# A change to a kernel

A Trainium2 kernel in Tile. Each change is traced through the code before it is run; then its result is given, and at the end why.

## The inputs

From the reference program:

~~~python
D_MODEL = 2048
BATCH = 1
SEQ = 256
DEPTH = 2
N_MEM = 256
N_MIXERS = 2
N_DIFF_LAYERS = (DEPTH + 1) // 2
N_MLA_LAYERS = DEPTH // 2
ROPE_THETA = 500000.0
Q_BLOCK = 128
EPS = 1e-6
DA_HEAD_DIM = 128
DA_HEADS = D_MODEL // (2 * DA_HEAD_DIM)
DA_ROT = DA_HEAD_DIM // 4
MLA_NOPE = 128
MLA_ROPE = 64
MLA_V = 128
MLA_HEADS = D_MODEL // MLA_V
MLA_Q_LORA = D_MODEL // 4
MLA_KV_LORA = D_MODEL // 4
CA_HEADS = 4
CA_HEAD_DIM = 128
D_FF = 4 * D_MODEL
kernel_name = "hybrid_diffattn_mla_memxattn_sqrelu"
_drawn_inputs = setup_inputs
def setup_inputs(seed: int = 0) -> dict:
    key = jax.random.key(seed)
    ks = jax.random.split(key, 22)
    D = D_MODEL
    return {
        "x": _normal(ks[0], (BATCH, SEQ, D), 1.0),
        "mem": _normal(ks[1], (BATCH, N_MEM, D), 1.0),
        "positions": jnp.broadcast_to(jnp.arange(SEQ, dtype=jnp.int32), (BATCH, SEQ)),
        "attn_norm": _gain(ks[2], (DEPTH, D)),
        "cross_norm": _gain(ks[3], (DEPTH, D)),
        "mlp_norm": _gain(ks[4], (DEPTH, D)),
        "mem_norm": _gain(ks[5], (D,)),
        "final_norm": _gain(ks[6], (D,)),
        "da_wqkv": _normal(ks[7], (N_DIFF_LAYERS, D, 3 * D), D ** -0.5),
        "da_lambda": _normal(ks[8], (N_DIFF_LAYERS, 4, DA_HEAD_DIM), 0.1),
        "da_subln": _gain(ks[9], (N_DIFF_LAYERS, 2 * DA_HEAD_DIM)),
        "da_wo": _normal(ks[10], (N_DIFF_LAYERS, D, D), D ** -0.5),
        "mla_wdown": _normal(ks[11], (N_MLA_LAYERS, D, MLA_Q_LORA + MLA_KV_LORA + MLA_ROPE), D ** -0.5),
        "mla_q_norm": _gain(ks[12], (N_MLA_LAYERS, MLA_Q_LORA)),
        "mla_kv_norm": _gain(ks[13], (N_MLA_LAYERS, MLA_KV_LORA)),
        "mla_wuq": _normal(ks[14], (N_MLA_LAYERS, MLA_Q_LORA, MLA_HEADS * (MLA_NOPE + MLA_ROPE)), MLA_Q_LORA ** -0.5),
        "mla_wukv": _normal(ks[15], (N_MLA_LAYERS, MLA_KV_LORA, MLA_HEADS * (MLA_NOPE + MLA_V)), MLA_KV_LORA ** -0.5),
        "mla_wo": _normal(ks[16], (N_MLA_LAYERS, MLA_HEADS * MLA_V, D), (MLA_HEADS * MLA_V) ** -0.5),
        "ca_wq": _normal(ks[17], (DEPTH, D, CA_HEADS * CA_HEAD_DIM), D ** -0.5),
        "ca_wkv": _normal(ks[18], (DEPTH, D, 2 * CA_HEADS * CA_HEAD_DIM), D ** -0.5),
        "ca_wo": _normal(ks[19], (DEPTH, CA_HEADS * CA_HEAD_DIM, D), (CA_HEADS * CA_HEAD_DIM) ** -0.5),
        "mlp_wup": _normal(ks[20], (DEPTH, D, D_FF), D ** -0.5),
        "mlp_wdown": _normal(ks[21], (DEPTH, D_FF, D), D_FF ** -0.5),
    }
def setup_inputs(seed=0):
    import zlib
    import numpy as np
    out = dict(_drawn_inputs(seed))
    spreads = {}
    factors = {'cross_norm': 8.0,
     'mlp_norm': 2.703,
     'mem_norm': 8.0,
     'final_norm': 2.789,
     'da_subln': 3.83,
     'mla_q_norm': 8.0,
     'mla_kv_norm': 8.0}
    for name, (base, spread) in spreads.items():
        noise = np.random.default_rng([zlib.crc32(name.encode()), seed]).standard_normal(out[name].shape)
        drawn = base * np.exp(spread * noise) if base else spread * noise
        out[name] = __import__('jax').numpy.asarray(drawn.astype(out[name].dtype))
    for name, factor in factors.items():
        out[name] = (out[name] * factor).astype(out[name].dtype)
    return out
~~~

## The kernel

This version passes the check below. Parts that the changes do not touch are left out, as marked.

~~~python
import math
from contextlib import ExitStack
import numpy as np
import concourse.bass as bass
import concourse.tile as tile
from concourse import mybir
from concourse._compat import with_exitstack
F32 = mybir.dt.float32
F32R = mybir.dt.float32r
I32 = mybir.dt.int32
AF = mybir.ActivationFunctionType
ALU = mybir.AluOpType
AX = mybir.AxisListType
P = 128
D = 2048
S = 256
NT = 2
# ... lines 18 to 27 stand in the diff
SC_DA = 1.0 / math.sqrt(128)
SC_MLA = 1.0 / math.sqrt(192)
SC_CA = 1.0 / math.sqrt(128)
DA_ROT, MLA_ROPE = 32, 64
NF = DA_ROT // 2 + MLA_ROPE // 2
G_ATTN, G_CROSS, G_MLP, G_MEM, G_Q, G_KV, G_SUB, NG = 0, 32, 64, 96, 112, 116, 120, 122
C_ID, C_MASK, C_FREQ, NC_ = 0, 128, 256, 256 + NF
@with_exitstack
def trunk(ctx, tc, x, xT, mem, memT, positions, gcols, gfinal, lam_vecs, consts, W, out):
    nc = tc.nc
    def pool(name, bufs, space=None):
        kw = {"space": space} if space else {}
        return ctx.enter_context(tc.tile_pool(name=name, bufs=bufs, **kw))
    keep = pool("keep", 1)
    wraw = pool("wraw", RAWS)
    whalf = pool("whalf", 4)
    units = pool("units", 12)
    work = pool("work", 2)
    small = pool("small", 3)
    banks = pool("banks", 8, bass.MemoryType.PSUM)
    serial = [0]
    def nm(s):
        serial[0] += 1
        return f"{s}_{serial[0]}"
    def unit():
        return units.tile([P, 2, 4, S], F32R, tag="unit", name=nm("unit"))
    def bank(tag="ax"):
        return banks.tile([P, CH], F32, tag="bank", name=nm(tag))
    clock = [0.0]
    side = []
    free_banks = [4]
    class Task:
        def __init__(self, gen):
            self.gen = gen
            self.done = False
            self.waits = None
            self.ready = clock[0]
            self.serial = serial[0]
            side.append(self)
            self.step()
        def step(self):
            try:
                d = next(self.gen)
            except StopIteration:
                self.done = True
                side.remove(self)
# ... lines 74 to 83 left out
                self.waits = None
                self.ready = clock[0]
            return self.ready
    def pump():
        while True:
            now = [t for t in side if t.due() <= clock[0]]
            if not now:
                return
            min(now, key=lambda t: (t.ready, t.serial)).step()
    def need(tasks):
        for task in tasks:
            while not task.done:
                nxt = min(side, key=lambda t: (t.due(), t.serial))
                clock[0] = max(clock[0], nxt.due())
                nxt.step()
    class Held:
        def __init__(self, tile):
            self.tile = tile
            self.tasks = []
        def run(self, gen):
            self.tasks.append(Task(gen))
            return self
        def get(self, half, kk, t):
            return self.tile[:, half, kk, t * P : (t + 1) * P]
        def __getitem__(self, i):
            return self.tile[i]
    def side_bank():
        while not free_banks[0]:
            yield 0.5
        free_banks[0] -= 1
        return bank()
    def give_back():
        free_banks[0] += 1
    def mmul(o, stationary, moving, start, stop, alone=True):
        n = 1
        for d in moving.shape[1:]:
            n *= d
        clock[0] += max(0.11, n / 2400 + 0.0133)
        return nc.tensor.matmul(o, stationary, moving, start=start, stop=stop, skip_group_check=not alone)
    def flip(o, src):
        clock[0] += 0.109
        nc.tensor.transpose(o, src, ident)
    def f32(ap):
        return ap.bitcast(F32)
    def load(dst, src, queue=None):
        tc.keep_in_program_order((queue or nc.sync).dma_start(dst, src))
# ... lines 130 to 135 stand in the diff
        raw = raw_tile()
        n = 4 * width
        m = n // loads
        for i in range(loads):
            load(raw[:, i * m : (i + 1) * m], src[:, i * m : (i + 1) * m], queue)
        return halves_of(raw, n, pieces)
    class split_pieces:
# ... lines 143 to 148 stand in the diff
            if at == 0:
# ... lines 150 to 156 stand in the diff
        split = split_pieces(raw, n, pieces)
        for _ in range(pieces):
            split.next()
        return split.halves
    plan = []
    ready = []
    begun = []
    AHEAD = 4
    def fill():
        while len(ready) < AHEAD and plan:
            job = plan.pop(0)
            if callable(job) and job not in begun:
                job.begin()
            if plan and callable(plan[0]):
                begun.append(plan[0])
                plan[0].begin()
            if callable(job):
                ready.append(job())
            else:
                name, i, width = job
                ready.append(split_weights(W[name][i, :, : 4 * width], width))
    taken = [0]
    hooks = {}
    def take():
        fill()
        got = ready.pop(0)
        fill()
        taken[0] += 1
        if taken[0] in hooks:
            for hook in hooks[taken[0]]:
                hook()
        return got
    def unit_part(o, a, h, hi, lo, t, first, last):
        width = o.shape[-1]
        for k in range(2):
            kk = 2 * h + k
            ah, al = a.get(0, kk, t), a.get(1, kk, t)
            wh = hi[:, k * width : (k + 1) * width]
            wl = lo[:, k * width : (k + 1) * width]
            mmul(o, ah, wh, first and kk == 0, False)
            mmul(o, ah, wl, False, False)
            mmul(o, al, wh, False, last and kk == 3)
        pump()
    def matmul_chunk(acts, width=CH, turns=False):
        ps = [bank("mm") for _ in range(NT)]
        n = len(acts)
        def part(u, h, hi, lo, t):
# ... lines 204 to 206 left out
        for u in range(n - 2 if turns else n):
            for h, (hi, lo) in enumerate(take()):
                ready_unit(u)
                for t in range(NT):
                    part(u, h, hi, lo, t)
        if turns:
# ... lines 213 to 215 left out
            for t in range(NT):
                for p in parts:
                    part(*p, t)
        return ps
    def chunk_T(acts, dst):
        ps = [bank("mm") for _ in range(2)]
# ... lines 222 to 236 left out
                pump()
        def task():
            for p in range(2):
                pair_T(dst, p, ps[p])
            yield T_TURN
        dst.run(task())
    def pair_T(dst, p, ps):
        hi = dst[:, 0, 2 * p : 2 * p + 2, :]
        src = ps.rearrange("p (h q) -> p h q", h=2)
        nc.scalar.copy(hi, src)
        nc.vector.tensor_tensor(dst[:, 1, 2 * p : 2 * p + 2, :], src, f32(hi), ALU.subtract)
    def mm3(o, sh, sl, mh, ml, start, stop):
        mmul(o, sh, mh, start, False)
        mmul(o, sh, ml, False, False)
        mmul(o, sl, mh, False, stop)
    const = work.tile([P, NC_], F32, tag="ev", name="const", padded_shape=[P, CH], bufs=EVS)
    g = keep.tile([P, NG], F32, name="g")
    pos = keep.tile([P, NT], I32, name="pos")
    lamv = work.tile([P, 4, P], F32, tag="ev", name="lamv", bufs=EVS)
    xs = [keep.tile([P, D], F32, name=f"x{t}") for t in range(NT)]
    identr = keep.tile([P, P], F32R, name="identr")
    ident = f32(identr)
    maskr = keep.tile([P, P], F32R, name="maskr")
    mhalf = keep.tile([P, 1], F32, name="mhalf")
    nc.vector.memset(mhalf, -0.5)
    def split(dst, t, src):
        n = src.shape[1]
        hi = dst[:, 0, :n, t * P : (t + 1) * P]
        nc.scalar.copy(hi, src)
        nc.vector.tensor_tensor(dst[:, 1, :n, t * P : (t + 1) * P], src, f32(hi), ALU.subtract)
    def scaled(src, cols):
        tmp = work.tile([P, 4, P], F32, tag="ev", name=nm("xg"), bufs=EVS)
        nc.vector.tensor_tensor(tmp, src, cols.unsqueeze(2).broadcast_to([P, 4, P]), ALU.mult)
        return tmp
    def transpose4(src, pt):
        for k in range(4):
            flip(pt[:, k * P : (k + 1) * P], src[:, k * P : (k + 1) * P])
        return pt.rearrange("p (k t) -> p k t", k=4)
    def given_unit(src, u, gcol, pieces=None):
        dst = Held(unit())
        rows = raw_tile().rearrange("p (k t) -> p k t", t=S)
        for k, n in ((0, 1), (1, 1), (2, 2)) if pieces else ((0, 2), (2, 2)):
            load(rows[:, k : k + n], src[:, 4 * u + k : 4 * u + k + n, :])
            if pieces and k == 0:
                load(g, gcols)
            for i in range(k, k + n):
# ... lines 283 to 293 stand in the diff
        nc.vector.tensor_scalar(r[:, :n], ss, 1.0 / count, EPS, ALU.mult, ALU.add)
        nc.gpsimd.tensor_tensor(r[:, :n], r[:, :n], mhalf.broadcast_to([P, n]), ALU.pow)
        return r
    def row_norm(ss, count):
        tot = small.tile([P, 1], F32, tag="tot", name=nm("tot"))
        nc.vector.tensor_reduce(tot, ss, AX.X, ALU.add)
        return rsqrt_mean(tot, 1, count)
    def times(r, c, keep_name):
        o = small.tile([P, 1], F32, tag="times", name=nm(keep_name))
        nc.vector.tensor_scalar(o, r, c, None, ALU.mult)
        return o
    class Stream:
        def __init__(self, gcol):
            self.gcol = gcol
            self.units = {}
            self.ss = [small.tile([P, 4], F32, tag="ss", name=nm("ss"), bufs=6) for _ in range(NT)]
        def feed(self, c, t, ps):
            if c not in self.units:
                self.units[c] = Held(unit())
            xc = xs[t][:, c * CH : (c + 1) * CH]
            def task():
                sum_squares(self.ss[t][:, c : c + 1], xc)
                yield T_ADD
                pt = transpose4(xc, ps)
                split(self.units[c], t, scaled(pt, g[:, self.gcol + 4 * c : self.gcol + 4 * c + 4]))
                yield T_TURN
            self.units[c].run(task())
        def done(self):
            self.rstd = [row_norm(self.ss[t], D)[:, 0:1] for t in range(NT)]
            return [self.units[c] for c in range(4)]
    class Forms(Stream):
        def __init__(self, gcol):
            super().__init__(gcol)
            self.raw = [raw_tile().rearrange("p (k t) -> p k t", t=P) for _ in range(NT)]
            self.forms = {}
        def form(self, key):
            if key not in self.forms:
                self.forms[key] = Held(unit().rearrange("p a k (h t) -> p a (k h) t", t=P))
            return self.forms[key]
        def pieces(self, key):
            f = self.form(key)
            return f.tasks, lambda half, kk: f[:, half, kk]
        def halves(self, key, x, src):
            f = self.form(key)
            hi = f[:, 0, 4 * x : 4 * x + 4]
            nc.scalar.copy(hi, src)
            nc.vector.tensor_tensor(f[:, 1, 4 * x : 4 * x + 4], src, f32(hi), ALU.subtract)
        def feed(self, c, t, ps):
            xc = xs[t][:, c * CH : (c + 1) * CH]
            def task():
# ... lines 344 to 346 left out
                rows = self.raw[t][:, 4 * c : 4 * c + 4]
                cols = g[:, self.gcol + 4 * c : self.gcol + 4 * c + 4]
                nc.vector.tensor_tensor(rows, pt, cols.unsqueeze(2).broadcast_to([P, 4, P]), ALU.mult)
# ... lines 350 to 352 left out
        def sums(self):
# ... lines 354 to 356 left out
            for x in range(2):
                views = [self.raw[t][:, 8 * h + 4 * x : 8 * h + 4 * x + 4] for t in range(NT) for h in range(2)]
# ... lines 359 to 361 left out
        def sums_of(self, x, a11, a12, a21, a22):
            for key, o, p, q, op in (
                ("s1", a22, a21, a22, ALU.subtract), ("s3", a21, a11, a21, ALU.subtract),
                ("s2", a22, a22, a11, ALU.subtract), ("s4", a12, a12, a22, ALU.add),
# ... lines 366 to 370 left out
            self.rstd = [row_norm(self.ss[t], D)[:, 0:1] for t in range(NT)]
            keys = ("s1", "s2", "s3", "s4")
            task = Task(self.sums())
            for key in keys:
                self.form(key).tasks.append(task)
            return self
        def unit_of(self, u):
            return FormUnit(self, u)
    class GivenForms(Forms):
        def __init__(self, units):
            self.units = units
            self.forms = {}
            task = Task(self.sums())
            for key in ("s1", "s2", "s3", "s4"):
                self.form(key).tasks.append(task)
        def sums(self):
            for x in range(2):
                rows = f32(unit()).rearrange("p a k t -> p (a k) t")
                for h in range(2):
                    part = self.units[2 * h + x].tile
                    in_turn(nc.vector.tensor_tensor(rows[:, 4 * h : 4 * h + 4], f32(part[:, 0]), f32(part[:, 1]), ALU.add))
                    yield T_TURN
                views = [rows[:, 4 * h : 4 * h + 4, t * P : (t + 1) * P] for t in range(NT) for h in range(2)]
                for _ in self.sums_of(x, *views):
                    yield T_TURN
        def pieces(self, key):
            if key in self.forms:
                return super().pieces(key)
            t, h = key
            return [], lambda half, kk: self.units[2 * h + kk // 4].get(half, kk % 4, t)
    class FormUnit:
        def __init__(self, forms, u):
            self.tiles = [forms.form((t, u // 2)) for t in range(NT)]
            self.at = 4 * (u % 2)
            self.tasks = [k for f in self.tiles for k in f.tasks]
        def get(self, half, kk, t):
            return self.tiles[t][:, half, self.at + kk]
    def add_residual(t, c, ps):
        xc = xs[t][:, c * CH : (c + 1) * CH]
        nc.vector.tensor_tensor(xc, xc, ps, ALU.add)
    def evacuate(ps, scale):
        e = work.tile([P, CH], F32, tag="ev", name=nm("ev"), bufs=EVS)
        nc.scalar.activation(e[:, : ps.shape[1]], ps, AF.Copy, scale=scale)
        return e
    def rope(view, cos, sin, heads, half):
        a, b = view[:, :, 0:half], view[:, :, half : 2 * half]
        c = cos.unsqueeze(1).broadcast_to([P, heads, half])
        s = sin.unsqueeze(1).broadcast_to([P, heads, half])
        m = [work.tile([P, heads, half], F32, tag=f"rope{i}", name=nm("rope"), padded_shape=[P, 4, 32], bufs=1) for i in range(2)]
        n = [work.tile([P, heads, half], F32, tag=f"rope{i + 2}", name=nm("rope"), padded_shape=[P, 4, 32], bufs=1) for i in range(2)]
        e = nc.gpsimd
        e.tensor_tensor(m[0], a, c, ALU.mult)
        e.tensor_tensor(m[1], b, s, ALU.mult)
        e.tensor_tensor(n[0], b, c, ALU.mult)
        e.tensor_tensor(n[1], a, s, ALU.mult)
        e.tensor_tensor(a, m[0], m[1], ALU.subtract)
        e.tensor_tensor(b, n[0], n[1], ALU.add)
    def heads_T(ps, t, scale, dst, rot=None, spare=False, given=None, given_wait=0.0):
        def task():
            while given and not given():
                yield 0.5
            e = evacuate(ps, scale() if given else scale)
            if rot:
                cos, sin, heads, half = rot
                rope(e.rearrange("p (h d) -> p h d", h=heads), cos, sin, heads, half)
            yield T_ROT + given_wait if rot else T_EV
            b = ps
            if spare:
                b = yield from side_bank()
            split(dst, t, transpose4(e, b))
            if spare:
                give_back()
            yield T_TURN
        dst.run(task())
    def values(ps, t, scale, dst):
        hi = dst[:, 0, 2 * t : 2 * t + 2, :].rearrange("p a b -> p (a b)")
        lo = dst[:, 1, 2 * t : 2 * t + 2, :].rearrange("p a b -> p (a b)")
        if scale is None:
            nc.scalar.copy(hi, ps)
            nc.vector.tensor_tensor(lo, ps, f32(hi), ALU.subtract)
            return
        nc.scalar.activation(hi, ps, AF.Copy, scale=scale)
        nc.vector.scalar_tensor_tensor(lo, ps, scale, f32(hi), ALU.mult, ALU.subtract)
    def val(v, half, kb, lo, n):
        return v[:, half, 2 * kb : 2 * kb + 2, :].rearrange("p a b -> p (a b)")[:, lo : lo + n]
    def softmax(sb, n, scale=None):
        w = CH // n
        nmax = small.tile([P, 4], F32, tag="nmax", name=nm("nmax"))
        ssum = small.tile([P, 4], F32, tag="ssum", name=nm("ssum"))
        pr = work.tile([P, CH], F32, tag="ev", name=nm("p"), bufs=EVS)
        nc.vector.tensor_reduce(nmax[:, :n], sb.rearrange("p (n k) -> p n k", n=n), AX.X, ALU.max, negate=True)
        if scale is not None:
            nc.vector.tensor_scalar(nmax[:, :n], nmax[:, :n], scale, None, ALU.mult)
        for i in range(n):
            nc.scalar.activation(
                pr[:, i * w : (i + 1) * w], sb[:, i * w : (i + 1) * w], AF.Exp,
                bias=nmax[:, i : i + 1], scale=1.0 if scale is None else scale, accum_out=ssum[:, i : i + 1],
            )
        rs = small.tile([P, 4], F32, tag="rsum", name=nm("rsum"))
        nc.vector.reciprocal(rs[:, :n], ssum[:, :n])
        return pr, rs
    def prob_T(src, n, pt):
        for i in range(n):
            flip(pt[:, i * P : (i + 1) * P], src[:, i * P : (i + 1) * P])
        o = raw_tile().bitcast(F32R)[:, : 2 * CH].rearrange("p (a c) -> p a c", a=2)
        nc.scalar.copy(o[:, 0, : n * P], pt[:, : n * P])
        nc.vector.tensor_tensor(o[:, 1, : n * P], pt[:, : n * P], f32(o[:, 0, : n * P]), ALU.subtract)
# ... lines 478 to 492 left out
    def attend4(score_pairs, inputs, v, dst, causal, row_scale=None):
        pTs = [raw_tile().bitcast(F32R).rearrange("p (a b c d) -> p a b c d", a=2, b=2, c=2) for _ in range(2)]
        def probs(t, heads, nk):
            sb = yield from side_bank()
            scores(sb, [score_pairs(h, nk) for h in heads], nk, t, False)
            if causal:
                view = sb[:, : len(heads) * nk].rearrange("p (m k) -> p m k", m=len(heads))[:, :, t * P :]
                nc.vector.tensor_tensor(view, view, f32(maskr).unsqueeze(1).broadcast_to([P, len(heads), P]), ALU.add)
            pr, rs = softmax(sb, len(heads), row_scale and row_scale[t])
            nc.vector.tensor_tensor(
                pr.rearrange("p (h k) -> p h k", k=nk), pr.rearrange("p (h k) -> p h k", k=nk),
                rs[:, : len(heads)].unsqueeze(2).broadcast_to([P, len(heads), nk]), ALU.mult,
# ... lines 505 to 508 left out
            for p in range(heads[0] // 2, heads[-1] // 2 + 1):
                at = (2 * p - heads[0]) * nb
                src = pt[:, at : at + 2 * nb].rearrange("p (h b) q -> p h b q", b=nb)
                hi = pTs[p][:, 0, :, :nb, t * P : (t + 1) * P]
                nc.scalar.copy(hi, src)
                nc.vector.tensor_tensor(pTs[p][:, 1, :, :nb, t * P : (t + 1) * P], src, f32(hi), ALU.subtract)
# ... lines 515 to 565 left out
    def attend_diff(q, k, v, dst, coef, subcols, slack):
        def block(t, heads, out):
            nk = (t + 1) * P
            sb = yield from side_bank()
            comps = [s for h in heads for s in (2 * h, 2 * h + 1)]
            scores(sb, [[(q, s, k[:, 0, s, :nk], k[:, 1, s, :nk])] for s in comps], nk, t, True)
            n = 2 * len(heads)
            pr, rs = softmax(sb, n)
            nc.vector.tensor_tensor(rs[:, :n], rs[:, :n], coef[:, :n], ALU.mult)
            a = work.tile([P, S], F32, tag="a", name=nm("a"))
            for i in range(len(heads)):
# ... lines 577 to 579 left out
                nc.vector.tensor_scalar(ai, p1, rs[:, 2 * i + 1 : 2 * i + 2], None, ALU.mult)
                nc.vector.scalar_tensor_tensor(ai, p0, rs[:, 2 * i : 2 * i + 1], ai, ALU.mult, ALU.add)
# ... lines 582 to 591 left out
            for i, h in enumerate(heads):
# ... lines 593 to 598 left out
        def normed(t, blocks, out):
# ... lines 600 to 602 left out
            ss = small.tile([P, 2], F32, tag="ss2", name=nm("ss2"))
# ... lines 604 to 606 left out
            os = work.tile([P, CH], F32, tag="ev", name=nm("os"), bufs=EVS)
            for h in range(2):
                nc.scalar.activation(os[:, h * S : (h + 1) * S], po[:, h * S : (h + 1) * S], AF.Copy, scale=r[:, h : h + 1])
            yield T_NORM + slack
            pt = transpose4(os, po)
            for i in range(4):
                hi = dst[:, 0, i, t * P : (t + 1) * P]
                nc.scalar.activation(hi, pt[:, i], AF.Copy, scale=subcols[:, i : i + 1])
                nc.vector.scalar_tensor_tensor(dst[:, 1, i, t * P : (t + 1) * P], pt[:, i], subcols[:, i : i + 1], f32(hi), ALU.mult, ALU.subtract)
# ... lines 616 to 640 left out
        plan.extend(j for line in mlp_lines[l] for item in line for j in item.jobs)
# ... lines 642 to 654 left out
    class Seven:
# ... lines 656 to 659 left out
        def __init__(self, name, chunk, b=None):
            self.name, self.chunk, self.b = name, chunk, b
            self.raw = {}
# ... lines 663 to 665 left out
        def fetch(self, i, j, x):
            raw = raw_tile()
            load(raw, self.source(i, j, x))
            return raw
        def begin(self, p, x):
            r, other = self.raw, None
# ... lines 672 to 678 left out
            if other is not None:
                in_turn(nc.vector.tensor_tensor(r[p, x], r[p, x], other, ALU.add))
        def added(self, o, block, x):
            tc.keep_in_program_order(nc.gpsimd.dma_start(o, self.source(*block, x), accum_op=ALU.add))
        def spent(self, p, x):
            if p in self.ADDED:
                after, block = self.ADDED[p]
                self.raw[after, x] = self.raw[p, x]
                self.added(self.raw[p, x], block, x)
        def job(self, p, x):
            def run():
                split = split_pieces(self.raw[p, x], 4 * CH, 2)
# ... lines 691 to 698 left out
        def products(self, a, u, copied, out):
            p, x = u
            tasks, form = a.pieces(self.A[p])
# ... lines 702 to 716 left out
            def add(o, p, q, op=ALU.add):
                nc.vector.tensor_tensor(o, p, q, op)
            def row(tag):
                return work.tile([P, CH], F32, tag="ev", name=nm(tag), bufs=EVS)
            c, b = copied, self.banks
            if p in ("p1", "p5"):
                c[p] = row(p)
                nc.scalar.copy(c[p], o)
            elif p == "p2":
                out(0, 0, o, row("r"))
            elif p == "p6":
                u2, c22 = c["p1"], c["p5"]
                u3, c12 = row("u3"), row("c12")
                add(u2, b["p6"], u2)
                add(c12, b["p3"], u2, ALU.subtract)
                out(0, 1, c12, c12)
                add(u3, b["p7"], u2)
                add(c22, c22, u3, ALU.subtract)
                out(1, 1, c22, c22)
                c["u3"] = u3
            elif p == "p4":
                u3 = c["u3"]
                add(u3, b["p4"], u3)
                out(1, 0, u3, u3)
    class Chained(Seven):
        def begin(self, p, x):
            r = self.raw
            if p in self.B:
                r[p, x] = self.fetch(*self.B[p], x)
            elif p == "p5":
                r[p, x], r["p7", x] = r["p1", x], self.fetch(0, 1, x)
                in_turn(nc.vector.tensor_tensor(r[p, x], r[p, x], r["p7", x], ALU.add))
        def spent(self, p, x):
            if p == "p5":
                self.added(self.raw["p7", x], (1, 1), x)
# ... lines 752 to 773 left out
        line, rest = first[:6], first[6:] + rest
        pairs = []
        held = None
# ... lines 777 to 790 left out
                extra -= 1
            line += [x1, rest.pop(0)]
        line += rest[:2] + held + rest[2:]
        return line, down(MLP_BLOCKS - 1)
    mlp_lines = {l: mlp_line(l) for l in range(2)}
    def diff_line(gi):
        values_of = lambda g: [("da_wqkv", 12 * g + 8 + u, CH) for u in range(4)]
        others = values_of(0) if gi == 0 else [("da_wo", 4 * c + gi - 1, CH) for c in range(4)]
        others = [Item(None, None, [job]) for job in others + values_of(gi + 1)]
        seven = Chained("da_wqkv", 3 * (gi + 1)).items()
        line, others = (others[:1], others[1:]) if gi else (others[:2], others[2:])
        for n in (1, 1, 1, 0, 1, 2, 1) if gi else (1, 1, 0, 0, 1, 2, 1):
            line += seven[:2] + others[:n]
            del seven[:2], others[:n]
        return line
    diff_lines = [diff_line(gi) for gi in range(3)]
    plan_k("da_wqkv", 8)
    for line in diff_lines:
        plan.extend(j for item in line for j in item.jobs)
    plan_rows("da_wo", 2)
    plan_k("ca_wkv0", 4)
    plan_rows("da_wo", 3)
    plan_cross(0)
    plan_mlp(0)
    plan_k("mla_wdown", 8, 3 * P)
    plan_k("mla_wdown_end", 4, 320)
    def plan_q(gi):
        plan.append(("mla_uq_rope", gi, 256))
        plan.append(("mla_uq", gi, CH))
    plan_q(0)
    for gi in range(4):
        if gi > 1:
            plan_rows("mla_wo", gi - 2)
        if gi == 0:
            plan_q(1)
        plan_k("mla_ukv", 2, start=2 * gi)
        if 0 < gi < 3:
            plan_q(gi + 1)
    plan_rows("mla_wo", 2)
    plan_k("ca_wkv1", 4)
    plan_rows("mla_wo", 3)
    plan_cross(1)
    plan_mlp(1)
    first = raw_tile()
    for i in range(4):
        load(first[:, i * CH : (i + 1) * CH], W["da_wqkv"][0][:, i * CH : (i + 1) * CH], nc.scalar)
# ... lines 837 to 843 stand in the diff
        nc.tensor.matmul(idle, blank[:, :P], blank, start=True, stop=True)
# ... lines 845 to 850 stand in the diff
        if 0 < u < 3:
            ready.append(split_weights(W["da_wqkv"][u], CH, loads=2))
            plan.pop(0)
    posf = keep.tile([P, NT], F32, name="posf")
    cos = keep.tile([P, NT, NF], F32, name="cos")
    sin = keep.tile([P, NT, NF], F32, name="sin")
    ang, turn = (
        work.tile([P, 4, 32], F32, tag=f"rope{i}", name=n, bufs=1)
        .rearrange("p a b -> p (a b)")[:, : NT * NF].rearrange("p (t f) -> p t f", t=NT)
        for i, n in enumerate(("ang", "turn"))
    )
    lp = work.tile([P, 2, P], F32, tag="a", name="lp")
    ls = keep.tile([P, 2], F32, name="ls")
    coef = keep.tile([P, 4], F32, name="coef")
    gsub = keep.tile([P, 4], F32, name="gsub")
    gq = keep.tile([P, 4], F32, name="gq")
    def x_pieces(at, n):
        for t, c in [(t, c) for t in range(NT) for c in range(4)][at : at + n]:
            xc = xs[t][:, c * CH : (c + 1) * CH]
            load(xc, x[t * P : (t + 1) * P, c * CH : (c + 1) * CH])
            sum_squares(norm.ss[t][:, c : c + 1], xc)
    def first_norm():
        x_pieces(6, 2)
        load(lamv, lam_vecs)
        norm.rstd = [row_norm(norm.ss[t], D)[:, 0:1] for t in range(NT)]
        da_scales.append(keep2(norm.rstd, SC_DA, "rq"))
        da_scales.append(keep2(norm.rstd, 1.0, "r1"))
        lambdas()
    def tables():
        nc.vector.tensor_copy(posf, pos)
        for t in range(NT):
            nc.vector.tensor_scalar(ang[:, t], const[:, C_FREQ : C_FREQ + NF], posf[:, t : t + 1], None, ALU.mult)
        MAGIC = 1.5 * 2.0**23
        PI_LE = 3.1415925
        nc.vector.tensor_scalar(turn, ang, 1.0 / (2.0 * math.pi), MAGIC, ALU.mult, ALU.add)
        nc.vector.tensor_scalar(turn, turn, MAGIC, None, ALU.subtract)
        for part in (6.28125, 0.0019350051879882812, 2.0 * math.pi - 6.28125 - 0.0019350051879882812):
            nc.vector.scalar_tensor_tensor(ang, turn, -part, ang, ALU.mult, ALU.add)
        nc.vector.tensor_scalar(ang, ang, PI_LE, -PI_LE, ALU.min, ALU.max)
        nc.scalar.activation(sin, ang, AF.Sin)
        nc.vector.tensor_scalar(turn, ang, math.pi / 2.0, -2.0 * math.pi, ALU.is_gt, ALU.mult)
        nc.vector.scalar_tensor_tensor(ang, ang, math.pi / 2.0, turn, ALU.add, ALU.add)
        nc.vector.tensor_scalar(ang, ang, PI_LE, -PI_LE, ALU.min, ALU.max)
        nc.scalar.activation(cos, ang, AF.Sin)
        nc.scalar.copy(identr, const[:, C_ID : C_ID + P])
        nc.scalar.copy(maskr, const[:, C_MASK : C_MASK + P])
    def lambdas():
        lv = lamv.rearrange("p (a b) d -> p a b d", b=2)
        nc.vector.tensor_tensor(lp, lv[:, :, 0, :], lv[:, :, 1, :], ALU.mult)
        nc.vector.tensor_reduce(ls, lp, AX.X, ALU.add)
        nc.scalar.activation(ls, ls, AF.Exp)
        nc.vector.memset(coef, 1.0)
        nc.vector.tensor_tensor(coef[:, 1:2], ls[:, 1:2], ls[:, 0:1], ALU.subtract)
        nc.vector.tensor_scalar(coef[:, 1:2], coef[:, 1:2], -LAMBDA_INIT, None, ALU.add)
        nc.vector.tensor_copy(coef[:, 3:4], coef[:, 1:2])
        for i in range(2):
            nc.vector.tensor_scalar(gq[:, 2 * i : 2 * i + 2], g[:, G_Q + 2 * i : G_Q + 2 * i + 2], SC_MLA, None, ALU.mult)
            nc.vector.tensor_scalar(gsub[:, 2 * i : 2 * i + 2], g[:, G_SUB : G_SUB + 2], 1.0 - LAMBDA_INIT, None, ALU.mult)
    mem_rstd = []
    def mem_norm():
        for t in range(NT):
            ss = small.tile([P, 4], F32, tag="ss", name=nm("ss"), bufs=6)
            rows = raw_tile()
# ... lines 914 to 917 left out
            k = keep.tile([P, 1], F32, name=nm("memr"))
            nc.vector.tensor_copy(k, r[:, 0:1])
            mem_rstd.append(k)
    def keep2(rs, scale, tag):
        o = []
        for t in range(NT):
            k = small.tile([P, 1], F32, tag=tag, name=nm(tag), bufs=4)
            nc.vector.tensor_scalar(k, rs[t], scale, None, ALU.mult)
            o.append(k)
        return o
    def mem_keys(m):
        mk = Held(unit())
        ps = matmul_chunk(m)
        for t in range(NT):
            heads_T(ps[t], t, mem_rstd[t], mk)
# ... lines 933 to 935 left out
        ps = matmul_chunk(m, turns=True)
# ... lines 937 to 960 left out
        held = ahead.pop(0) + project_kv(0)
# ... lines 962 to 988 left out
    def mlp(l, norm, gnext):
# ... lines 990 to 993 left out
        def out(b, c, t, src, r, wait):
# ... lines 995 to 997 left out
            def task():
                nc.scalar.activation(r, src, AF.Relu, scale=rstd[t])
# ... lines 1000 to 1006 left out
        def finish_chunk(of, ps, nxt):
            for t in range(NT):
                if of.kind == "up":
                    r = work.tile([P, CH], F32, tag="ev", name=nm("ev"), bufs=EVS)
# ... lines 1011 to 1019 left out
        def run(line, nxt=None):
# ... lines 1021 to 1045 left out
        line, end = mlp_lines[l]
# ... lines 1047 to 1057 left out
    da_scales = []
# ... lines 1059 to 1067 left out
    hooks[3] = (lambda: x_pieces(4, 2),)
    hooks[4] = (first_norm,)
    hd = DA_ROT // 2
    def rotation(t):
        return cos[:, t, :hd], sin[:, t, :hd], 4, hd
    def chunk_steps(units_in, finish):
        n = len(units_in)
        ps = [bank("mm") for _ in range(NT)]
        for u, act in enumerate(units_in):
            need(act.tasks)
            for h, (hi, lo) in enumerate(take()):
                for t in range(NT):
                    unit_part(ps[t], act, h, hi, lo, t, u == 0, u == n - 1)
            if u == n - 1:
                finish(ps)
            yield
    def value_steps(dst):
        def finish(ps):
            v = unit()
            for t in range(NT):
                values(ps[t], t, da_scales[1][t], v)
            dst.append(v)
        yield from chunk_steps(acts, finish)
    def output_steps(o):
        for c in range(4):
            def finish(ps):
                for t in range(NT):
                    add_residual(t, c, ps[t])
            yield from chunk_steps([o], finish)
    def rotated_T(src, r, t, i, dst, free):
        nc.scalar.activation(r, src, AF.Copy, scale=da_scales[i][t])
        rope(r.rearrange("p (h d) -> p h d", h=4), *rotation(t))
        def task():
            yield T_ROT + 4.0
            while not free():
                yield 0.5
            b = yield from side_bank()
            split(dst, t, transpose4(r, b))
            give_back()
            yield T_TURN
        dst.run(task())
    def attend_group(q, k, v, slack):
        o = Held(unit())
        attend_diff(q, k, lambda: v[0] if v else None, o, coef, gsub, slack)
        return o
    q, k = Held(unit()), Held(unit())
# ... lines 1114 to 1120 stand in the diff
        o = attend_group(q, k, v, 5.0)
        nq, nk, nv = Held(unit()), Held(unit()), []
        other = value_steps(v) if gi == 0 else output_steps(before)
        other_then = value_steps(nv)
        def produced(t, c, src, r, o=o, pair=(nq, nk)):
            rotated_T(src, r, t, c, pair[c], lambda: all(task.done for task in o.tasks))
        for item in line:
            if item.of is not None:
                item.of.products(made[0], item.u, copied, produced)
            elif next(other, 0) == 0:
                next(other_then)
        next(other_then, 0)
        q, k, v, before = nq, nk, nv, o
    free_banks[0] += 1
    o = attend_group(q, k, v, 0.0)
    m = []
    def memory_unit(c):
        if c == 1:
            mem_norm()
        m.append(given_unit(memT, c, G_MEM))
    project_group(before, each=memory_unit)
    mk = mem_keys(m)
    norm = Stream(G_CROSS)
    project_group(o, norm)
    norm = cross(0, norm, m, mk)
    norm = mlp(0, norm, G_ATTN + 16)
    acts = norm.done()
    rk = keep2(norm.rstd, 1.0, "r1")
    hm = MLA_ROPE // 2
    krope = Held(raw_tile().bitcast(F32R)[:, : 4 * S].rearrange("p (a k t) -> p a k t", a=2, k=2))
    LAT = 3 * P
    def latent_piece(es, at, ps, lo, n):
        for t in range(NT):
            nc.scalar.activation(es[t][:, at : at + n], ps[t][:, lo : lo + n], AF.Copy, scale=rk[t])
    def latent(es, gcols):
        dst = Held(unit())
        def task(t):
            yield T_LAT
            b = yield from side_bank()
            split(dst, t, scaled(transpose4(es[t], b), gcols))
            give_back()
            yield T_TURN
        for t in range(NT):
            ss = small.tile([P, 1], F32, tag="ssl", name=nm("ssl"))
            sum_squares(ss, es[t])
            r = rsqrt_mean(ss, 1, CH)
            nc.scalar.activation(es[t], es[t], AF.Copy, scale=r[:, 0:1])
            dst.run(task(t))
        return dst
    def latent_rows():
        return [work.tile([P, CH], F32, tag="ev", name=nm("lat"), bufs=EVS) for _ in range(NT)]
    eq, ekv = latent_rows(), latent_rows()
    ps = matmul_chunk(acts, LAT)
    latent_piece(eq, 0, ps, 0, LAT)
    ps = matmul_chunk(acts, LAT)
    latent_piece(eq, LAT, ps, 0, CH - LAT)
    latent_piece(ekv, 0, ps, CH - LAT, 2 * LAT - CH)
    cq = latent(eq, gq)
    ps = matmul_chunk(acts, 320)
    latent_piece(ekv, 2 * LAT - CH, ps, 0, 2 * P)
    ropes = []
    for t in range(NT):
        e = work.tile([P, 2, P], F32, tag="a", name=nm("kr"))
        nc.vector.memset(e, 0.0)
        nc.scalar.activation(e[:, 0, 0:64], ps[t][:, 2 * P : 2 * P + 64], AF.Copy, scale=rk[t])
        ropes.append(e)
    ckv = latent(ekv, g[:, G_KV : G_KV + 4])
    def shared_key():
        for t in range(NT):
            e = ropes[t]
            rope(e[:, 0:1, 0:64], cos[:, t, hd:], sin[:, t, hd:], 1, hm)
            nc.vector.tensor_copy(e[:, 1, 64:128], e[:, 0, 0:64])
        yield T_ROT
        b = yield from side_bank()
        for t in range(NT):
            pt = b[:, 2 * t * P : 2 * (t + 1) * P]
            for i in range(2):
                flip(pt[:, i * P : (i + 1) * P], ropes[t][:, i, :])
        for t in range(NT):
            split(krope, t, b[:, 2 * t * P : 2 * (t + 1) * P].rearrange("p (k t) -> p k t", k=2))
        give_back()
        yield T_TURN
    def project_q(gi):
        qr, q = Held(unit()[:, :, :2]), Held(unit())
        ps = matmul_chunk([cq], 256)
        def rotated(ps):
            es = []
            for t in range(NT):
                e = evacuate(ps[t][:, :256], 1.0)
                rope(e[:, :256].rearrange("p (h d) -> p h d", h=4), cos[:, t, hd:], sin[:, t, hd:], 4, hm)
                es.append(e)
            yield T_ROT
            b = yield from side_bank()
            for t in range(NT):
                pt = b[:, 2 * t * P : 2 * (t + 1) * P]
                for i in range(2):
                    flip(pt[:, i * P : (i + 1) * P], es[t][:, i * P : (i + 1) * P])
            for t in range(NT):
                split(qr, t, b[:, 2 * t * P : 2 * (t + 1) * P].rearrange("p (k t) -> p k t", k=2))
            give_back()
            yield T_TURN
        qr.run(rotated(ps))
        if gi == 0:
            krope.run(shared_key())
        chunk_T([cq], q)
        return [qr, q]
    def project_kv(gi):
        k, v = Held(unit()), unit()
        chunk_T([ckv], k)
        ps = matmul_chunk([ckv])
        for t in range(NT):
            values(ps[t], t, None, v)
# ... lines 1233 to 1247 left out
    ss = [small.tile([P, 4], F32, tag="ss", name=nm("ss"), bufs=6) for _ in range(NT)]
    def finish(c, t, ps):
        cc = slice(c * CH, (c + 1) * CH)
        sum_squares(ss[t][:, c : c + 1], xs[t][:, cc])
        if c < 3:
            nc.gpsimd.tensor_tensor(xs[t][:, cc], xs[t][:, cc], gf[:, cc], ALU.mult)
            return
        r = row_norm(ss[t], D)
        for i in (3, 0, 1, 2):
            cc = slice(i * CH, (i + 1) * CH)
            y = xs[t][:, cc]
            if i == 3:
                nc.vector.scalar_tensor_tensor(y, y, r[:, 0:1], gf[:, cc], ALU.mult, ALU.mult)
            elif i == 2:
                nc.vector.tensor_scalar(y, y, r[:, 0:1], None, ALU.mult)
            else:
                nc.scalar.activation(y, y, AF.Copy, scale=r[:, 0:1])
# ... lines 1265 to 1335 left out
~~~

## The check

Each version is built for the chip and then run in the instruction-level simulator with its race detector on. The run must end, and the outputs must be finite and agree with the reference within bounds. A version can fail by a data race, a semaphore race, a deadlock, NaN or inf, wrong values, a read of memory that it has not written, or a refusal by the build. The simulator fills memory that was never written with NaN and refuses most reads of bytes that still belong to an earlier tile. Tile gives a tile its slot at its first write; tiles of one tag take their slots in the order in which the code first writes them, while other ready work may be reordered; a deadlock over slots is found when the kernel is built. The race detector takes semaphore waits and drains, with what follows from them, as order. Queue order serves between TensorE's matmuls and transposes, except in the row-tile case below; on another engine it does not order a compute instruction's write after an earlier compute instruction's read, whatever the distance. It also counts as data races, when nothing orders them, two engines on one PSUM bank and 32-partition quadrant, reads included; two matmuls from different row tiles of one tiling mode into one bank and quadrant; and two Pool instructions in which different Q7 cores both read or both write the same 16 partitions, the cores being counted from each operand's start partition. A wait on an engine's compute instruction covers its earlier compute instructions. Most reads of SBUF or PSUM bytes last written under another tensor's name are refused, padding included.

## Change 1, to the kernel above

~~~diff
--- before.py
+++ after.py
@@ -18,10 +18,10 @@
 CH = 512
 EPS = 1e-6
 WARM = 13
-RAWS = 7
+RAWS = 8
 MLP_BLOCKS = 8
 SEVEN = (1, 2, 3, 4, 5, 6, 7)
-EVS = 7
+EVS = 3
 T_EV, T_TURN, T_ROT, T_SM, T_SQ, T_ADD, T_NORM, T_LAT = 2.6, 2.6, 12.0, 6.5, 4.4, 2.2, 6.5, 6.0
 NEG = -1.0e30
 LAMBDA_INIT = 0.8 - 0.6 * math.exp(-0.3 * 0)
@@ -130,6 +130,8 @@
     def in_turn(ins):
         tc.stamp_issue_order_token(ins.ins, "weights")
         return ins
+    def opening(ins):
+        tc.stamp_issue_order_token(ins.ins, "opening")
     def raw_tile():
         return wraw.tile([P, 4 * CH], F32, tag="raw", name=nm("raw"))
     def split_weights(src, width, pieces=2, loads=1, queue=None):
@@ -143,6 +145,7 @@
         def __init__(self, raw, n, pieces):
             self.raw, self.n, self.m, self.i = raw, n, n // pieces, 0
             self.halves = []
+            self.placed = None
         def next(self):
             m, i = self.m, self.i
             at = i * m % (self.n // 2)
@@ -150,7 +153,9 @@
                 self.halves.append([whalf.tile([P, 2 * CH], F32R, tag=tag, name=nm(tag)) for tag in ("whi", "wlo")])
             hi, lo = (w[:, at : at + m] for w in self.halves[-1])
             r = self.raw[:, i * m : (i + 1) * m]
-            nc.scalar.copy(hi, r)
+            cast = nc.scalar.copy(hi, r)
+            if self.placed:
+                self.placed(cast)
             in_turn(nc.vector.tensor_tensor(lo, r, f32(hi), ALU.subtract))
             self.i += 1
     def halves_of(raw, n=4 * CH, pieces=2):
@@ -283,11 +288,13 @@
                 if pieces:
                     pieces.next()
                 raw, hi, gain = rows[:, i], dst[:, 0, i], g[:, gcol + 4 * u + i : gcol + 4 * u + i + 1]
-                nc.scalar.activation(hi, raw, AF.Copy, scale=gain)
+                part = nc.scalar.activation(hi, raw, AF.Copy, scale=gain)
+                if pieces:
+                    opening(part)
                 nc.vector.scalar_tensor_tensor(dst[:, 1, i], raw, gain, f32(hi), ALU.mult, ALU.subtract)
         return dst
     def sum_squares(acc, src):
-        junk = work.tile([P, CH], mybir.dt.bfloat16, tag="junk", name=nm("junk"), bufs=1)
+        junk = work.tile([P, CH], mybir.dt.bfloat16, tag="a", name=nm("junk"))
         nc.scalar.activation(junk[:, : src.shape[1]], src, AF.Square, accum_out=acc)
     def rsqrt_mean(ss, n, count, extra=None):
         r = small.tile([P, 4], F32, tag="rs", name=nm("rs"))
@@ -837,7 +844,7 @@
     plan.pop(0)
     warm = keep.tile([P, 1], F32, name="warm")
     nc.scalar.activation(warm, mhalf, AF.Exp)
-    blank = work.tile([P, CH], mybir.dt.bfloat16, tag="junk", name="blank", bufs=1)
+    blank = work.tile([P, CH], mybir.dt.bfloat16, tag="a", name="blank")
     nc.vector.memset(blank, 0.0)
     idle = bank()
     for _ in range(WARM):
@@ -845,6 +852,7 @@
     acts = []
     norm = Stream(G_ATTN)
     pieces = split_pieces(first, 4 * CH, 4)
+    pieces.placed = opening
     ready.append(pieces.halves)
     for u in range(4):
         acts.append(given_unit(xT, u, G_ATTN, pieces if u == 0 else None))
@@ -1114,7 +1122,7 @@
     for i, dst in enumerate((q, k)):
         ps = matmul_chunk(acts)
         for t in range(NT):
-            heads_T(ps[t], t, lambda i=i, t=t: da_scales[i][t], dst, rotation(t), given=lambda: da_scales, given_wait=8.0 if i else 12.0, spare=True)
+            heads_T(ps[t], t, lambda i=i, t=t: da_scales[i][t], dst, rotation(t), given=lambda: da_scales, given_wait=8.0 if i else 12.0 + 3.0 * t, spare=True)
     v, before, copied = [], None, {}
     free_banks[0] -= 1
     for gi, line in enumerate(diff_lines):
~~~

### Trace

**Step 1. The hunks, in order.**
- Constants: `RAWS` 7→8 (tag "raw", 8 KiB per slot); `EVS` 7→3 (tag "ev", 2 KiB per slot).
- New helper `opening`, which stamps an issue-order token "opening".
- `split_pieces`: new field `placed`, called on each ScalarE cast.
- `given_unit`: with `pieces`, the ScalarE activation is stamped too.
- `sum_squares`: `junk` leaves its own tag "junk" (bufs=1) for tag "a", with the `work` pool's 2 slots.
- `blank`: the same move to tag "a".
- `pieces.placed = opening` for the first weight tile.
- `heads_T`: `given_wait` for q becomes `12.0 + 3.0 * t`, which is emission timing only.

**Step 2. Space.** "raw" grows by 8192 bytes per partition. "ev" shrinks by 4 × 2048 = 8192. Tag "junk" (512 bf16, 1024 bytes) disappears. Tag "a" already holds `[P, S]` F32 and `[P, 2, P]` F32, 1024 bytes each, so its slots do not grow. The net is −1024 bytes, and space is not the fault.

**Step 3. The "opening" token.** `placed` receives the ScalarE instruction; `opening` uses `ins.ins`, the same form as `in_turn`. The stamped instructions alternate in the code: cast piece 0, activation of i=0, cast piece 1, activation of i=1, and so on. Each activation needs only its own `load(rows...)` and each cast only the `first` load. Neither depends on a later stamped one, so an order equal to code order makes no cycle. `self.placed = None` is set in `__init__` before any `next()`, and `pieces.placed = opening` precedes the first `given_unit`. Nothing fails here.

**Step 4. `blank` in tag "a".** `memset` writes all 512 columns before the WARM matmuls read them. The next "a" writers are `junk` tiles, write-only and released at once. `lp` in `lambdas` comes after the `junk` tiles of `x_pieces`, and none of those needs `lp`. The opening closes cleanly.

**Step 5. The "ev" tag with 3 slots, at `latent_rows`.** `eq, ekv = latent_rows(), latent_rows()` gives four tiles. First writes run eq0, eq1 (first `latent_piece`), then ekv0, ekv1 (`latent_piece(ekv, 0, ...)`). With 3 slots, ekv1 must take eq0's slot. Is that a cycle? eq0's last reader is `transpose4(es[t], b)` in the task of `latent(eq, gq)`. Before it come `sum_squares`, `rsqrt_mean` and the scaling activation. Those need eq0, an "a" slot and a bank. The `xg` tile of `scaled` follows in tag order, but the flips that free eq0 come before it. The bank of that task follows the two banks of the 320 chunk, whose matmuls need no "ev" tile. Other ready work may be moved ahead, so ekv1 can get eq0's slot. No cycle from this one alone.

**Step 6. Tag "a" at the same place.** The order of first writes in code is:
1. junk(eq0), junk(eq1), in `latent(eq, gq)`.
2. `e = work.tile([P, 2, P], F32, tag="a", ...)` twice: ropes[0], ropes[1], first written by `nc.vector.memset(e, 0.0)`.
3. junk(ekv0), junk(ekv1), in `ckv = latent(ekv, ...)`.

Two slots exist. After item 2 both belong to ropes[0] and ropes[1]. junk(ekv0) therefore waits until ropes[0] is released. Its last reader is `flip(pt[...], ropes[t][:, i, :])` in `shared_key`, run by `krope.run(shared_key())` inside `project_q(0)`. Formerly `junk` had its own tag, so this wait did not exist.

**Step 7. Can `shared_key`'s flips run without junk(ekv0)?** They write a bank from `side_bank()`, tag "bank". First writes of that tag go in code order. Which is emitted first, the ekv banks or this one? The ekv tasks start at clock c0 with `yield T_LAT`, so they are due at c0+6. `shared_key` starts no earlier than c0 (it follows the matmuls of `matmul_chunk([cq], 256)`) and does `yield T_ROT`, so it is due at c0+12 or later. `need` picks the smallest due time and `pump` the smallest `ready`; the ekv tasks win both ways. So ekv's banks are first written earlier in the order.

The chain is:
- `shared_key`'s first flip waits behind the first flip of ekv0 into its bank (tag order).
- That flip reads es[0] after `nc.scalar.activation(es[t], ..., scale=r[:, 0:1])`.
- `r` comes from `ss`, which `sum_squares` writes by the same instruction that writes junk(ekv0).
- junk(ekv0) waits for ropes[0], which waits for `shared_key`'s flips.

That is a closed cycle. Having spare banks among the 8 does not help, since the order of first writes holds it.

**Step 8. A second closing of the same ring.** `shared_key`'s `rope` uses tags rope0..rope3 (bufs=1) after those of `rotated(ps)`. `rotated` evacuates two "ev" tiles. With ekv0 and ekv1 stuck unread, one "ev" slot remains. The second evacuation needs the first one's flips, which go to a bank taken after another `T_ROT`, again behind ekv's. The smaller `EVS` tightens the knot independently of step 7's bank for `shared_key`.

**Step 9. `Seven.products` with 3 "ev" slots.** At p6, rows p1, p5 and c12 are live when `add(u3, b["p7"], u2)` first writes u3. p1 is read by that very instruction and p5 afterwards, so only c12 can go. It goes only when `rotated_T`'s flips run, emitted after `free()`, meaning all attention tasks of the group. Those tasks write `pr` and `os` in "ev", and any emitted later than u3 queue behind it. Whether that also closes depends on interleaving and on omitted lines of `attend_diff`; it is left open, and it points the same way.

**Step 10. Weighing.** The tokens, the space and the opening hold. The two ropes tiles fill tag "a" before ekv's `junk`, and their release lies behind ekv's own transposes. The builder would find this slot cycle before any simulation. The forecast is a deadlock, with step 9's knot as a possible earlier one of the same kind.

Verdict before the run: it deadlocks (chance of passing: 7 in 100).

### Result

The version deadlocked.

~~~text
DeadlockException: Deadlock detected!
Tile os_238_1177 (needed by I-1178, InstActivation from kernel.py::616) is waiting for a slot of tag 'ev' of pool 'work' (bufs=3); all of that tag's slots are held by p1_149_787, p5_166_879, r_221_1132.
Tile whi_242_1211 (needed by I-1213, InstTensorCopy from kernel.py::156) is waiting for a slot of tag 'whi' of pool 'whalf' (bufs=4); all of that tag's slots are held by whi_216_1107, whi_218_1111, whi_229_1148, whi_231_1152.
Tile raw_305_1513 (needed by I-1514, InstDMACopy from kernel.py::129) is waiting for a slot of tag 'raw' of pool 'wraw' (bufs=8); all of that tag's slots are held by raw_125_654, raw_133_705, raw_265_1296, raw_270_1342, raw_271_1344, raw_277_1379, raw_293_1466, raw_294_1469.
If the tiles on a line above must be live at the same time, raise bufs= for their tag or give some of them another tag.
  line 1341, in kernel: nc, arrays = build(*_layout(inputs))
  line 1336, in build: with tile.TileContext(nc, schedule_with_timeline_sim=True) as tc, tc.manual_schedule(engines={mybir.EngineType.PE}):
~~~

## Why change 1 failed

Another version passed the same check. Against the failing version:

~~~diff
--- before.py
+++ after.py
@@ -18,10 +18,10 @@
 CH = 512
 EPS = 1e-6
 WARM = 13
-RAWS = 8
+RAWS = 7
 MLP_BLOCKS = 8
 SEVEN = (1, 2, 3, 4, 5, 6, 7)
-EVS = 3
+EVS = 7
 T_EV, T_TURN, T_ROT, T_SM, T_SQ, T_ADD, T_NORM, T_LAT = 2.6, 2.6, 12.0, 6.5, 4.4, 2.2, 6.5, 6.0
 NEG = -1.0e30
 LAMBDA_INIT = 0.8 - 0.6 * math.exp(-0.3 * 0)
@@ -424,14 +424,13 @@
         c = cos.unsqueeze(1).broadcast_to([P, heads, half])
         s = sin.unsqueeze(1).broadcast_to([P, heads, half])
         m = [work.tile([P, heads, half], F32, tag=f"rope{i}", name=nm("rope"), padded_shape=[P, 4, 32], bufs=1) for i in range(2)]
-        n = [work.tile([P, heads, half], F32, tag=f"rope{i + 2}", name=nm("rope"), padded_shape=[P, 4, 32], bufs=1) for i in range(2)]
         e = nc.gpsimd
-        e.tensor_tensor(m[0], a, c, ALU.mult)
+        e.tensor_tensor(m[0], a, s, ALU.mult)
         e.tensor_tensor(m[1], b, s, ALU.mult)
-        e.tensor_tensor(n[0], b, c, ALU.mult)
-        e.tensor_tensor(n[1], a, s, ALU.mult)
-        e.tensor_tensor(a, m[0], m[1], ALU.subtract)
-        e.tensor_tensor(b, n[0], n[1], ALU.add)
+        e.tensor_tensor(a, a, c, ALU.mult)
+        e.tensor_tensor(b, b, c, ALU.mult)
+        e.tensor_tensor(a, a, m[1], ALU.subtract)
+        e.tensor_tensor(b, b, m[0], ALU.add)
     def heads_T(ps, t, scale, dst, rot=None, spare=False, given=None, given_wait=0.0):
         def task():
             while given and not given():
@@ -1155,6 +1154,7 @@
     acts = norm.done()
     rk = keep2(norm.rstd, 1.0, "r1")
     hm = MLA_ROPE // 2
+    kraw = raw_tile()
     krope = Held(raw_tile().bitcast(F32R)[:, : 4 * S].rearrange("p (a k t) -> p a k t", a=2, k=2))
     LAT = 3 * P
     def latent_piece(es, at, ps, lo, n):
@@ -1188,7 +1188,7 @@
     latent_piece(ekv, 2 * LAT - CH, ps, 0, 2 * P)
     ropes = []
     for t in range(NT):
-        e = work.tile([P, 2, P], F32, tag="a", name=nm("kr"))
+        e = kraw[:, 2 * t * P : 2 * (t + 1) * P].rearrange("p (k d) -> p k d", k=2)
         nc.vector.memset(e, 0.0)
         nc.scalar.activation(e[:, 0, 0:64], ps[t][:, 2 * P : 2 * P + 64], AF.Copy, scale=rk[t])
         ropes.append(e)
~~~

`EVS = 3` causes it. The message has `os_238_1177` waiting for tag 'ev', whose three slots are held by `p1_149_787`, `p5_166_879` and `r_221_1132`.

In `products`, p1 and p5 each run `c[p] = row(p)`, and both rows are kept until p6 reads them as `u2, c22`. Then p2 runs `out(0, 0, o, row("r"))`, a third row. `rotated_T` reads `r` in `transpose4(r, b)`, emitted only after `free()`, that is `all(task.done for task in o.tasks)`.

The `normed` task of that same group writes `os` and then transposes it. Its first write finds no slot. `r` is released only behind `o`'s tasks. p1 and p5 are released only after p6's additions have written `c12` and `u3`, and these rows of tag 'ev' are first written in the code after `os`, so they queue behind it for a slot. So nothing frees a slot. The waits of `whi_242_1211` and `raw_305_1513` are likely consequences: their holders wait for TensorE work behind that transpose.

The deciding rule, from the check's text and the message, is that a tile takes its slot at its first write and must find one free. The same `products` and `normed` lines pass with `EVS = 7`, four slots beyond p1, p5 and r. Restoring that line together with `RAWS = 7` cures the reported deadlock; the first hunk holds both.

On a chip. The build stops while the instructions are being ordered, so no program exists and nothing reaches a chip.

The trace in hindsight. The outcome was reached by a cause the message does not report: steps 6 to 8 blame tag "a" and `ropes`, and no line of the message names tag "a". Step 9 came nearest, with the right tag, p1, p5 and `os`, but placed the knot at p6. It missed p2's `row("r")`, which the message shows as the third holder, before any p6 row has a slot. It also rested on left-out lines of `attend_diff` and was left open; the result settles it as a deadlock.

The cycle of steps 6 and 7 follows from the printed lines but was not run, because the build stopped earlier. The passing version does not have it: `e = kraw[...]` takes `ropes` out of tag "a". Step 8 rests on that same cycle and was not run either. Step 2's −1024 bytes recounts correctly. Step 3 is false in "Each activation needs only its own `load(rows...)`": it also reads `gain` from `g`, but `load(g, gcols)` stands before the loop, so the conclusion is unharmed.

To carry over. When `bufs` of a shared tag is cut, list at each stage the tiles of that tag still awaiting a later reader, here p1, p5 and r across p2. Then check that the instructions that release them do not wait, by data, by tag order or by TensorE's written order, for the next first write, in whichever task it falls.
